# A change to a kernel

A Trainium2 kernel in raw Bass. Each change is traced through the code before it is run; then its result is given, and at the end why.

## The inputs

From the reference program:

~~~python
D_MODEL = 1024
BATCH = 1
SEQ = 256
DEPTH = 1
N_HEADS_DIL = 6
N_HEADS_MOBA = 6
N_HEADS_MEM = 4
N_HEADS_MIX = N_HEADS_DIL + N_HEADS_MOBA + N_HEADS_MEM
HEAD_DIM = D_MODEL // N_HEADS_MIX
W_DIL = N_HEADS_DIL * HEAD_DIM
W_MOBA = N_HEADS_MOBA * HEAD_DIM
W_MEM = N_HEADS_MEM * HEAD_DIM
MIX_WIDTH = W_DIL + W_MOBA + W_MEM
IN_WIDTH = 3 * W_DIL + 3 * W_MOBA + W_MEM
DIL_CONFIGS = ((128, 1), (512, 4), (2048, 16))
BAND_BLOCK = 128
MOBA_BLOCK = 256
MOBA_TOPK = 3
MOBA_QBLOCK = 128
MEM_LEN = 256
PEER_HEADS = 8
PEER_NKEYS = 128
PEER_EXPERTS = PEER_NKEYS * PEER_NKEYS
PEER_TOPK = 16
PEER_DKEY = 256
PEER_CHUNK = 128
RMS_EPS = 1e-6
NEG_INF = -1e30
DEPTH_2 = 2
CHUNK = 64
Q_BLOCK = 128
EPS = 1e-6
HEAD_DIM_2 = 64
FOX_HEADS = 8
FOX_W = FOX_HEADS * HEAD_DIM_2
SB_HEADS = 8
SB_W = SB_HEADS * HEAD_DIM_2
MLA_HEADS = 8
MLA_Q_RANK = 384
MLA_KV_RANK = 256
MLA_NOPE = 64
MLA_ROPE = 32
MLA_V = 64
MLA_W = MLA_HEADS * MLA_V
ROPE_BASE = 10000.0
N_BRANCH = 3
def setup_inputs(seed=0):
    out = dict(first_inputs(seed))
    for name, value in second_inputs(seed + 1).items():
        if name != "x":
            out[name + "_2"] = value
    return out
def setup_inputs(seed=0):
    import zlib
    import numpy as np
    out = dict(_drawn_inputs(seed))
    spreads = {}
    factors = {'qg_dil': 4.753,
     'kg_dil': 4.646,
     'qg_moba': 3.911,
     'kg_moba': 4.167,
     'qg_mem': 4.331,
     'kg_mem': 3.908,
     'g_memtok': 3.229,
     'og_dil': 3.725,
     'og_moba': 3.534,
     'og_mem': 4.26,
     'g_ffn': 2.944,
     'g_mix_2': 2.832,
     'b_ada_2': 5.403,
     'g_mla_q_2': 8.0,
     'w_mla_uq_2': 2.874,
     'g_mla_kv_2': 8.0}
    for name, (base, spread) in spreads.items():
        noise = np.random.default_rng([zlib.crc32(name.encode()), seed]).standard_normal(out[name].shape)
        drawn = base * np.exp(spread * noise) if base else spread * noise
        out[name] = jnp.asarray(drawn.astype(out[name].dtype))
    for name, factor in factors.items():
        out[name] = (out[name] * factor).astype(out[name].dtype)
    return out
~~~

## The kernel

This version passes the check below. Parts that the changes do not touch are left out, as marked.

~~~python
import math
from contextlib import ExitStack
import numpy as np
import concourse.bass as bass
from concourse import mybir
F32 = mybir.dt.float32
F32R = mybir.dt.float32r
U32 = mybir.dt.uint32
I32 = mybir.dt.int32
ALU = mybir.AluOpType
ACT = mybir.ActivationFunctionType
AX_X = mybir.AxisListType.X
P = 128
D = 1024
DC = D // P
S = 256
HD = 64
EPS = 1e-6
NEG = -1e30
SCALE = 1.0 / math.sqrt(HD)
MLA_SCALE = 96 ** -0.5
NLAYER = 2
FT = 22
NKEY = 128
LOWEST = -3.0e38
RING = 6
W_IN_QK, W_IN_V, MEM_K, MEM_V, W_OUT1, PEER_Q = 14, 8, 2, 2, 8, 16
ADA = 48
PEER_SLOTS = 2 * NKEY
S_QK = 0
S_V = S_QK + W_IN_QK
S_MEM = S_V + W_IN_V
S_OUT1 = S_MEM + MEM_K + MEM_V
S_PQ = S_OUT1 + W_OUT1
S_PEER = S_PQ + PEER_Q
S_LAYER = S_PEER + PEER_SLOTS
PEER_HALVES, FFN_HALVES = 2 * PEER_SLOTS, 6 * FT
L_F, L_FQK, L_FV, L_KR, L_QL, L_KVL, L_SQK, L_SV, L_UQ, L_UK, L_UV, L_GATE, L_WO, L_OUT, L_FFN, L_SLOTS = (
    int(x) for x in np.cumsum([0, 1, 8, 4, 2, 3, 2, 8, 4, 4, 2, 2, 24, 12, 8, 3 * FT]))
NSLOT = S_LAYER + NLAYER * L_SLOTS
assert S_LAYER % RING == 0 and L_SLOTS % RING == 0
T_QK, T_V, T_MEM, T_PQ, T_KEYS, T_TURN, T_LAYER = (
    int(x) for x in np.cumsum([0, W_IN_QK, 4, 4, PEER_Q, 8, 3]))
LT_F, LT_FQK, LT_FV, LT_KR, LT_QL, LT_KVL, LT_SQK, LT_SV, LT_UQ, LT_UK, LT_UV, LT_GATE, L_TILES = (
    int(x) for x in np.cumsum([0, 1, 8, 2, 2, 3, 2, 8, 2, 8, 4, 2, 24]))
assert L_TILES % 2 == 0
N_X, N_MEM, N_GROUP, N_PEER, N_LAYER, L_NORMS = 0, 1, 2, 5, 6, 4
LN_MIX, LN_CQ, LN_CKV, LN_FFN = range(4)
HEADS1, HEADS2, SBH = 16, 16, 8
M_OUT1, L_MIX = 8, 32
C_ONES, C_BONES, C_IDENT, C_TRI, C_CAUS, C_CHNK, C_SB01, C_SBNEG, C_IOTA, C_IOTA16, C_INV, C_KEEP = (
    int(x) for x in np.cumsum([0, 128, 128, 128, 128, 384, 384, 384, 384, 128, 16, 2]))
E_DIST, E_LOGM, E_COLS = 0, 384, 768
# ... lines 54 to 61 left out
    def rows(f):
        q = np.arange(S)[:, None]
        k = np.arange(S)[None, :]
        m = np.broadcast_to(f(q, k), (S, S))
        return np.concatenate([m[:P, :P], m[P:, :]], axis=1).astype(np.float32)
    def cols(f):
        k = np.arange(S)[:, None]
        q = np.arange(S)[None, :]
        m = np.broadcast_to(f(q, k), (S, S))
        return np.concatenate([m[:P, :], m[P:, P:]], axis=1).astype(np.float32)
# ... lines 72 to 82 left out
    def seen(q, k):
        d = q - k
        n = ((d >= 0) & (d <= 128)).astype(int) + ((d >= 0) & (d % 4 == 0)) + ((d >= 0) & (d % 16 == 0))
        return np.where(n > 0, np.log(np.maximum(n, 1)), NEG)
    early[:, E_LOGM:E_LOGM + 384] = rows(seen)
    return keep, early
def head_rows():
    sel = np.zeros((8, 8 * P), np.float32)
    for h in range(8):
        sel[h, h * P:(h + 1) * P] = 1
    return sel
SLOPES = [2.0 ** (-8.0 * n / 12) for n in range(1, 13)]
DIL_SLOPES, MOBA_SLOPES = SLOPES[0::2], SLOPES[1::2]
V_GMIX, V_GMEM, V_GQK, V_OG, V_GFFN, V_C, V_GFIN, V_B2, V_LAYER = (
    int(x) for x in np.cumsum([0, 8, 8, 16, 8, 8, 8, 8, 2]))
VL_GMIX, VL_GFFN, VL_GQ, VL_GKV, VL_BADA, VL_BF, VL_COLS = (
    int(x) for x in np.cumsum([0, 8, 8, 3, 2, 48, 1]))
VN = V_B2 + 0
VN = V_LAYER + NLAYER * VL_COLS
def build(nc, stream, consts, early, vecs, x_in, mem_in, keys_in, pos_in, cond_in, sel_in, ada_in, out):
    with ExitStack() as ctx:
        def sb(name, shape, dt=F32):
            return ctx.enter_context(nc.sbuf_tensor(name, shape, dt))
        def sem(name):
            return ctx.enter_context(nc.semaphore(name))
# ... lines 108 to 110 left out
        uT = sb("uT", [P, DC, S])
# ... lines 112 to 120 left out
        u_hi = nc.alloc_sbuf_tensor_at("u_hi", [P, DC, S], F32R, offset=sq_at)
        u_lo = nc.alloc_sbuf_tensor_at("u_lo", [P, DC, S], F32R, offset=uT_at)
# ... lines 123 to 133 left out
            def __init__(self):
                self.at = 0
            def __call__(self, *shape):
                n = int(np.prod(shape))
                v = arena[:, self.at:self.at + n]
                self.at += n
                assert self.at <= NKEY * S
                if len(shape) == 2:
                    v = v.rearrange("p (a b) -> p a b", a=shape[0])
                if len(shape) == 3:
                    v = v.rearrange("p (a b c) -> p a b c", a=shape[0], b=shape[1])
                return v
# ... lines 146 to 178 left out
        G = arena[:, :].rearrange("p (i t) -> p i t", i=NKEY)
# ... lines 180 to 201 left out
        gates = cut(24, S)
# ... lines 203 to 212 left out
        bank = [ctx.enter_context(nc.psum_tensor(f"bank{i}", [P, 512], F32)) for i in range(8)]
        ONES = cst[:, C_ONES:C_ONES + P]
        BONES = cst[:, C_BONES:C_BONES + P]
        IDENT = cst[:, C_IDENT:C_IDENT + P]
        TRI = cst[:, C_TRI:C_TRI + P]
# ... lines 218 to 231 left out
        tile_full = sem("tile_full")
# ... lines 233 to 255 left out
        usplit_ready = sem("normed_parts_ready")
# ... lines 257 to 292 left out
        def layer_col(n):
            return V_LAYER + n
        @block.sync
        def _(sp):
# ... lines 297 to 306 left out
            with sp.Fori(1, 1 + nfirst) as it:
                for s in range(RING):
                    sp.wait_ge(slot_begun, it * RING + (s + 2 - RING))
                    sp.dma_start(ring[:, s, :], stream[it * RING + s]).then_inc(loaded[s], 16)
            sp.wait_ge(mix_taken, M_OUT1)
            sp.dma_start(keysT, keys_in).then_inc(keys_loaded, 16)
            with sp.Fori(1 + nfirst, NSLOT // RING) as it:
                for s in range(RING):
                    sp.wait_ge(slot_begun, it * RING + (s + 2 - RING))
                    sp.dma_start(ring[:, s, :], stream[it * RING + s]).then_inc(loaded[s], 16)
            sp.wait_ge(fin_ready, 1)
            sp.dma_start(out, uT[:, :, :]).then_inc(stored, 16)
            sp.wait_ge(stored, 16)
        @block.tensor
        def _(pe):
            def slot(n, uses=0):
                pe.wait_ge(loaded[n % RING], (uses + (n // RING + 1)) * 16)
                return ring[:, n % RING, :]
            def free_bank(t, more=0):
                if not isinstance(more, int) or t >= 2:
                    pe.wait_ge(tile_out, more + (t - 1))
                return bank[t % 2]
            def linear(n, t, src, kc, uses=0, more=0, width=P):
                w = slot(n, uses)
                b = free_bank(t, more)
                for c in range(kc):
                    m = pe.matmul(b[0:width, 0:S], w[:, c * width:(c + 1) * width], src[:, c, :],
                                  start=c == 0, stop=c == kc - 1)
                    if c == 0:
                        m.then_inc(slot_begun, 1)
                m.then_inc(tile_full, 1)
                return m
            def tokens_major(n, t, src, kc, per, width, uses=0, more=0):
                for c in range(kc):
                    if c % per == 0:
                        w = slot(n + c // per, uses)
                    if c == 0:
                        pe.wait_ge(tile_out, more + t) if (t or not isinstance(more, int)) else None
                    for tt in range(2):
                        m = pe.matmul(bank[(t + tt) % 2][:, 0:width], src[:, c, tt * P:(tt + 1) * P],
                                      w[:, (c % per) * width:(c % per + 1) * width],
                                      start=c == 0, stop=c == kc - 1)
                        if c % per == 0 and tt == 0:
                            m.then_inc(slot_begun, 1)
                m.then_inc(tile_full, 2)
            def square_sum(k, chunks, more=0):
                pe.wait_ge(sq_ready, more + (k + 1))
                for c in range(chunks):
                    m = pe.matmul(bank[2][:, 0:S], ONES, sq[:, c, :], start=c == 0, stop=c == chunks - 1)
                m.then_inc(sum_ready, 1)
            def attention(heads, n0, pair0, kind, more=0, pmore=0):
                def c(m, v):
                    return m + v
                def scores(a):
                    pe.wait_ge(score_read, more + max(n0, n0 + a - 1)) if (a >= 2 or not isinstance(more, int)) else None
                    b = bank[2 + a % 2]
                    parts = kind(a)
                    for qt, lo, hi, col in ([(0, 0, 256, 0), (1, 0, 256, 256)] if heads[a][0]
                                            else [(0, 0, 128, 0), (1, 0, 256, 128)]):
                        for i, (lhs, rhs) in enumerate(parts):
                            m = pe.matmul(b[:, col:col + hi - lo], lhs(qt), rhs[:, lo:hi],
                                          start=i == 0, stop=i == len(parts) - 1)
                    m.then_inc(score_full, 1)
                def turn(a):
                    pe.wait_ge(prob_ready, more + n0 + a + 1)
                    if a >= 2 or not isinstance(more, int):
                        pe.wait_ge(pt_copied, more + max(n0, n0 + a - 1))
                    b, pr = bank[4 + a % 2], pr_sb[:, a % 3, :]
                    moves = ([(0, 0), (256, 128), (128, 256), (384, 384)] if heads[a][0]
                             else [(0, 0), (128, 128), (256, 256)])
                    for s, d in moves:
                        m = pe.transpose(b[:, d:d + P], pr[:, s:s + P], IDENT)
                    m.then_inc(pt_full, 1)
                def values(a):
                    full, v, h = heads[a]
                    pe.wait_ge(pt_copied, more + n0 + a + 1)
                    if a % 2 == 0 and (a >= 4 or not isinstance(pmore, int)):
                        pe.wait_ge(out_taken, pmore + max(pair0, pair0 + a // 2 - 1))
                    o = bank[6 + (a // 2) % 2][(a % 2) * HD:(a % 2 + 1) * HD, 0:S]
                    pt = pt_sb[:, a % 2, :]
                    pe.matmul(o, v[:, 0, h * HD:(h + 1) * HD], pt[:, 0:256], start=True, stop=False)
                    if full:
                        m = pe.matmul(o, v[:, 1, h * HD:(h + 1) * HD], pt[:, 256:512], start=False, stop=True)
                    else:
                        m = pe.matmul(o[:, P:S], v[:, 1, h * HD:(h + 1) * HD], pt[:, 256:384],
                                      start=False, stop=True)
                    m.then_inc(pv_full, 1)
                for a in range(len(heads) + 3):
                    if a < len(heads):
                        scores(a)
                    if 0 <= a - 2 < len(heads):
                        turn(a - 2)
                    if 0 <= a - 3:
                        values(a - 3)
# ... lines 401 to 419 left out
            def kind1(a):
                qt, kt, _, _, _, h = heads1[a]
                p0 = (h % 2) * HD
                return [(lambda q: qk[p0:p0 + HD, qt, q * P:(q + 1) * P], qk[p0:p0 + HD, kt, :])]
# ... lines 424 to 426 left out
            pe.wait_ge(og_ready, 1)
            def mix(n, j, src, kc, c0=0, uses=0, more=0, base=0):
                w = slot(n, uses)
                if j >= 2 or not isinstance(more, int):
                    pe.wait_ge(mix_taken, more + (j - 1))
                for c in range(kc):
                    m = pe.matmul(bank[4 + j % 2][:, 0:S], w[:, (c0 + c) * P:(c0 + c + 1) * P], src[:, c, :],
                                  start=c == 0, stop=c == kc - 1)
                    if c == 0 and c0 == 0:
                        m.then_inc(slot_begun, 1)
                m.then_inc(mix_full, 1)
# ... lines 438 to 445 left out
            for j in range(8):
                tt, g0 = j // 4, (j % 4) * 4
                b = free_bank(T_KEYS + j)
                for g in range(4):
                    side, h = (g0 + g) // 8, (g0 + g) % 8
                    m = pe.matmul(b[:, g * P:(g + 1) * P], qry[:, 2 * h + side, tt * P:(tt + 1) * P],
                                  keysT[:, g0 + g, :], start=True, stop=True)
                m.then_inc(tile_full, 1)
            pe.wait_ge(picks_ready, 1)
            for k in range(3):
                b = free_bank(T_TURN + k)
                for tt in range(2):
                    m = pe.transpose(b[:, tt * P:(tt + 1) * P], picks[:, k, tt, :], IDENT)
                m.then_inc(tile_full, 1)
            pe.wait_ge(tile_out, T_LAYER)
            pe.drain().then_inc(pg_full, 2)
            with pe.Fori(0, S // 8) as it:
# ... lines 463 to 469 left out
            def zero_sums():
                pe.wait_ge(acc_zero, 1)
                for b in range(4):
                    pe.matmul(bank[4 + b][:, :], act2[:, 0, 0:P], cst[:, C_IDENT:C_IDENT + 512],
                              start=True, stop=False, skip_group_check=True)
            def passes(h, before, outs, u, l, **flags):
                pe.wait_ge(lo_ready, before + (h + 1))
                for c in range(4):
                    cc = (h % 2) * 4 + c
                    hi = part_hi[:, h % 4, c * P:(c + 1) * P]
                    lo = part_lo[:, h % 4, c * P:(c + 1) * P]
                    o, first, last = outs(cc)
                    m = pe.matmul(o, hi, u(cc), start=first, stop=False, **flags)
                    if c == 0 and h % 2 == 0:
                        m.then_inc(slot_begun, 1)
                    m = pe.matmul(o, hi, l(cc), start=False, stop=False, **flags)
                    if c == 0:
                        m.then_inc(half_begun, 1)
                    m = pe.matmul(o, lo, u(cc), start=False, stop=last, **flags)
                return m
            def expert_act(i, k, turns):
                more = turns * 6
                if not isinstance(more, int) or i >= 2:
                    pe.wait_ge(gelu_done, more + i)
                for h in (2 * k, 2 * k + 1):
                    m = passes(h, turns * 24, lambda c: (bank[i % 2][:, 0:S], c == 0, c == DC - 1),
                               lambda c: u_hi[:, c, :], lambda c: u_lo[:, c, :])
                m.then_inc(a_full, 1)
            def expert_sum(i, k, turns):
                pe.wait_ge(w_ready, turns * 6 + (i + 1))
                for h in (2 * k, 2 * k + 1):
                    m = passes(h, turns * 24, lambda c: (bank[4 + c // 2][:, (c % 2) * S:(c % 2 + 1) * S], False, False),
                               lambda c: w_hi[:, i % 2, :], lambda c: w_lo[:, i % 2, :], skip_group_check=True)
                m.then_inc(y_step, 1)
            zero_sums()
            pe.wait_ge(pg_out, S // 4 + 2)
            pe.wait_ge(usplit_ready, 1)
            expert_act(0, 0, 0)
            with pe.Fori(0, (NKEY - 2) // 6) as it:
                for r in range(1, 7):
                    expert_act(r, 2 * r - 1, it)
# ... lines 511 to 515 left out
            with pe.Fori(0, NLAYER) as l:
                uses, tiles = l * (L_SLOTS // RING), l * L_TILES
                def lin(n, t, src, kc, width=P):
                    linear(S_LAYER + n, T_LAYER + t, src, kc, uses, tiles, width)
                square_sum(N_LAYER + LN_MIX, DC, l * L_NORMS)
                pe.wait_ge(u_ready, l * 2 + 4)
                lin(L_F, LT_F, uT, DC, 8)
                for j in range(8):
                    lin(L_FQK + j, LT_FQK + j, uT, DC)
                tokens_major(S_LAYER + L_FV, T_LAYER + LT_FV, uT, DC, 2, 512, uses, tiles)
                for n0, t0, k in ((L_KR, LT_KR, 2), (L_QL, LT_QL, 3), (L_KVL, LT_KVL, 2), (L_SQK, LT_SQK, 8)):
                    for j in range(k):
                        lin(n0 + j, t0 + j, uT, DC)
                tokens_major(S_LAYER + L_SV, T_LAYER + LT_SV, uT, DC, 2, 512, uses, tiles)
                square_sum(N_LAYER + LN_CQ, 3, l * L_NORMS)
                square_sum(N_LAYER + LN_CKV, 2, l * L_NORMS)
                pe.wait_ge(cq_ready, l + 1)
                for j in range(8):
                    w = slot(S_LAYER + L_UQ + j // 2, uses)
                    b = free_bank(T_LAYER + LT_UQ + j, tiles)
                    for c in range(3):
                        m = pe.matmul(b[:, 0:S], w[:, ((j % 2) * 3 + c) * P:((j % 2) * 3 + c + 1) * P], qlT[:, c, :],
                                      start=c == 0, stop=c == 2)
                        if c == 0 and j % 2 == 0:
                            m.then_inc(slot_begun, 1)
                    m.then_inc(tile_full, 1)
                for j in range(4):
                    w = slot(S_LAYER + L_UK + j // 2, uses)
                    b = free_bank(T_LAYER + LT_UK + j, tiles)
                    for c in range(2):
                        m = pe.matmul(b[:, 0:S], w[:, ((j % 2) * 2 + c) * P:((j % 2) * 2 + c + 1) * P], kvlT[:, c, :],
                                      start=c == 0, stop=c == 1)
                        if c == 0 and j % 2 == 0:
                            m.then_inc(slot_begun, 1)
                    m.then_inc(tile_full, 1)
                tokens_major(S_LAYER + L_UV, T_LAYER + LT_UV, kvlT, 2, 1, 512, uses, tiles)
                with pe.Fori(0, 24 // RING) as it:
                    for s in range(RING):
                        linear(S_LAYER + L_GATE + s, T_LAYER + LT_GATE + s, uT, DC, uses + it, tiles + it * RING)
                pe.wait_ge(cum_ready, l + 1)
                pe.wait_ge(sel_loaded, 16)
                pe.wait_ge(rot_ready, l + 1)
                def kind2(a):
                    h = a % 8
                    p0, r0 = (h % 2) * HD, (h % 4) * 32
                    if a < 8:
                        return [(lambda q: fqk[p0:p0 + HD, h // 2, q * P:(q + 1) * P], fqk[p0:p0 + HD, 4 + h // 2, :]),
                                (lambda q: sel[0:8, h * P:(h + 1) * P], ncum[0:8, 1, :])]
                    return [(lambda q: uq[p0:p0 + HD, h // 2, q * P:(q + 1) * P], ukT[p0:p0 + HD, h // 2, :]),
                            (lambda q: qrT[r0:r0 + 32, h // 4, q * P:(q + 1) * P], krT[r0:r0 + 32, 0, :])]
                attention([(False, f_v if a < 8 else m_v, a % 8) for a in range(16)], HEADS1, 8, kind2,
                          l * HEADS2, l * 12)
                def sb_z(b):
                    if b >= 2:
                        pe.wait_ge(z_copied, l * SBH + b - 1)
                    else:
                        pe.wait_ge(score_read, l * HEADS2 + HEADS1 + HEADS2)
                    p0 = (b % 2) * HD
                    q, k = sqk[p0:p0 + HD, b // 2, :], sqk[p0:p0 + HD, 4 + b // 2, :]
                    o = bank[2 + b % 2]
                    pe.matmul(o[:, 0:256], k[:, 0:P], q, start=True, stop=True)
                    pe.matmul(o[:, 256:384], k[:, P:S], q[:, P:S], start=True, stop=True).then_inc(z_full, 1)
                def sb_suffix(b):
                    pe.wait_ge(sp_ready, l * SBH + b + 1)
                    if b >= 2:
                        pe.wait_ge(ex_ready, l * SBH + b - 1)
                    o, s_ = bank[4 + b % 2], sp_sb[:, b % 3, :]
                    pe.matmul(o[:, 256:384], TRI, s_[:, 256:384], start=True, stop=True)
                    pe.matmul(o[:, 0:256], TRI, s_[:, 0:256], start=True, stop=False)
                    pe.matmul(o[:, P:S], ONES, s_[:, 256:384], start=False, stop=True).then_inc(c_full, 1)
                def sb_values(b):
                    pe.wait_ge(a_ready, l * SBH + b + 1)
                    if b % 2 == 0:
                        pe.wait_ge(out_taken, l * 12 + 8 + 8 + max(0, b // 2 - 1))
                    o = bank[6 + (b // 2) % 2][(b % 2) * HD:(b % 2 + 1) * HD, 0:S]
                    a_ = e_sb[:, b % 3, :]
                    pe.matmul(o, s_v[:, 0, b * HD:(b + 1) * HD], a_[:, 0:256], start=True, stop=False)
                    pe.matmul(o[:, P:S], s_v[:, 1, b * HD:(b + 1) * HD], a_[:, 256:384],
                              start=False, stop=True).then_inc(sbpv_full, 1)
                for b in range(SBH + 2):
                    if b < SBH:
                        sb_z(b)
                    if 0 <= b - 1 < SBH:
                        sb_suffix(b - 1)
                    if b >= 2:
                        sb_values(b - 2)
                for br in range(3):
                    if br == 0:
                        pe.wait_ge(out_taken, l * 12 + 8 + 12)
                    for j in range(8):
                        mix(S_LAYER + L_WO + br * 4 + j // 2, M_OUT1 + br * 8 + j, yT[:, br * 4:br * 4 + 4, :], 4,
                            (j % 2) * 4, uses, l * L_MIX)
                pe.wait_ge(merged_ready, l + 1)
                for j in range(8):
                    mix(S_LAYER + L_OUT + j, M_OUT1 + 24 + j, merged, DC, 0, uses, l * L_MIX)
                square_sum(N_LAYER + LN_FFN, DC, l * L_NORMS)
                pe.wait_ge(usplit_ready, l + 2)
                before = l * FFN_HALVES + PEER_HALVES
                def ffn_in(k, b, before):
                    for h in (2 * k, 2 * k + 1):
                        m = passes(h, before, lambda c: (bank[b][:, 0:S], c == 0, c == DC - 1),
                                   lambda c: u_hi[:, c, :], lambda c: u_lo[:, c, :])
                    return m
                def ffn_up(f, k, more, before):
                    if f >= 2:
                        pe.wait_ge(silu_done, more + (f - 1))
                    ffn_in(k, 2 * (f % 2), before).then_inc(g_full, 1)
                    if f >= 2:
                        pe.wait_ge(h_ready, more + (f - 1))
                    ffn_in(k + 1, 1 + 2 * (f % 2), before).then_inc(up_full, 1)
                def ffn_down(f, k, more, before):
                    pe.wait_ge(h_ready, more + (f + 1))
                    for h in (2 * k, 2 * k + 1):
                        m = passes(h, before,
                                   lambda c: (bank[4 + c // 2][:, (c % 2) * S:(c % 2 + 1) * S], False, False),
                                   lambda c: w_hi[:, f % 2, :], lambda c: w_lo[:, f % 2, :], skip_group_check=True)
                    m.then_inc(d_step, 1)
                ffn_up(0, 0, l * FT, before)
                pe.wait_ge(mix_taken, l * L_MIX + M_OUT1 + L_MIX)
                pe.wait_ge(acc_zero, l + 2)
                for b in range(4):
                    pe.matmul(bank[4 + b][:, :], wgt2[:, 1, 0:P], cst[:, C_IDENT:C_IDENT + 512],
                              start=True, stop=False, skip_group_check=True)
                ffn_up(1, 2, l * FT, before)
                ffn_down(0, 4, l * FT, before)
                with pe.Fori(0, (FT - 2) // 2) as it:
                    for r in (2, 3):
                        ffn_up(r, 3 * r - 1, l * FT + it * 2, before + it * 12)
                        ffn_down(r - 1, 3 * r + 1, l * FT + it * 2, before + it * 12)
                ffn_down(FT - 1, 3 * FT - 1, l * FT, before)
            square_sum(N_LAYER + NLAYER * L_NORMS, DC)
        @block.scalar
        def _(act):
            def evict(t, dst, more=0, func=ACT.Copy, scale=1.0, bias=0.0, width=S, rows=P, cols=None):
                act.wait_ge(tile_full, more + (t + 1))
                src = bank[t % 2][0:rows, 0:width]
                return act.activation(dst, src, func, scale=scale, bias=bias).then_inc(tile_out, 1)
            def take_root(k, width, more=0):
                act.wait_ge(sum_ready, more + (k + 1))
                act.activation(root[:, 0:S], bank[2][:, 0:S], ACT.Sqrt, scale=1.0 / width,
                               bias=small[:, 0:1]).then_inc(root_ready, 1)
            def attention(fulls, n0, more=0):
                def exps(a):
                    act.wait_ge(max_ready, more + n0 + a + 1)
                    if a >= 3 or not isinstance(more, int):
                        act.wait_ge(pt_full, more + max(n0, n0 + a - 2))
                    w = 256 if fulls[a] else 128
                    for qt in range(2):
                        lo, hi = (0, w) if qt == 0 else (w, w + 256)
                        m = act.activation(pr_sb[:, a % 3, lo:hi], sc_sb[:, a % 3, lo:hi], ACT.Exp,
                                           bias=small[:, 8 + 2 * (a % 3) + qt:9 + 2 * (a % 3) + qt],
                                           accum_out=small[:, 16 + 2 * (a % 3) + qt:17 + 2 * (a % 3) + qt])
                    m.then_inc(exp_done, 1)
                def copy(a):
                    act.wait_ge(pt_full, more + n0 + a + 1)
                    if a >= 2 or not isinstance(more, int):
                        act.wait_ge(pv_full, more + max(n0, n0 + a - 1))
                    w = 512 if fulls[a] else 384
                    act.activation(pt_sb[:, a % 2, 0:w], bank[4 + a % 2][:, 0:w], ACT.Copy).then_inc(pt_copied, 1)
                for a in range(len(fulls) + 2):
                    if a < len(fulls):
                        exps(a)
                    if a >= 2:
                        copy(a - 2)
# ... lines 680 to 720 left out
            def gelu(i, more):
                act.wait_ge(a_full, more + (i + 1))
                if not isinstance(more, int) or i >= 2:
                    act.wait_ge(w_ready, more + (i - 1))
                act.activation(act2[:, i % 2, :], bank[i % 2][:, 0:S], ACT.Gelu).then_inc(gelu_done, 1)
            def split_slot(n, k, uses, before):
                act.wait_ge(loaded[n % RING], (uses + (n // RING + 1)) * 16)
                for h in (2 * k, 2 * k + 1):
                    if h >= 4 or not isinstance(before, int):
                        act.wait_ge(half_begun, before + (h - 2))
                    act.activation(part_hi[:, h % 4, :], ring[:, n % RING, (h % 2) * 512:(h % 2 + 1) * 512],
                                   ACT.Copy).then_inc(hi_ready, 1)
            def high_parts(k, turns):
                split_slot(S_PEER + k, k, turns * 2, turns * 24)
# ... lines 735 to 741 left out
            def fetch_ada(r, it):
                act.wait_ge(ada_used, it * 6 + (r + 1))
                act.dma_start(ada_w, ada_in[it * 6 + r]).then_inc(ada_loaded, 16)
            with act.Fori(0, NLAYER * ADA // 6) as it:
                for r in range(6):
                    fetch_ada(r, it)
                    high_parts(2 * r + 4, it)
                    gelu(2 + r, it * 6)
                    high_parts(2 * r + 5, it)
            with act.Fori(NLAYER * ADA // 6, (NKEY - 2) // 6) as it:
                for r in range(6):
                    high_parts(2 * r + 4, it)
# ... lines 754 to 759 left out
            with act.Fori(0, NLAYER) as l:
                tiles = l * L_TILES
                def ev(t, dst, **kw):
                    return evict(T_LAYER + t, dst, tiles, **kw)
                take_root(N_LAYER + LN_MIX, D, l * L_NORMS)
                ev(LT_F, fb[0:8, 0, :], rows=8, func=ACT.Identity, bias=small[0:8, 1:2])
                for j in range(8):
                    ev(LT_FQK + j, fqk[:, j, :], scale=SCALE if j < 4 else 1.0)
                for tt in range(2):
                    ev(LT_FV + tt, f_v[:, tt, :], width=512)
                for j in range(2):
                    ev(LT_KR + j, kr_raw[:, j, :])
                for j in range(3):
                    ev(LT_QL + j, qlT[:, j, :])
                for j in range(2):
                    ev(LT_KVL + j, kvlT[:, j, :])
                act.activation(fb[0:8, 1, :], fb[0:8, 0, :], ACT.Abs)
                act.drain()
                act.activation(fb[0:8, 2, :], fb[0:8, 1, :], ACT.Exp, scale=-1.0)
                act.drain()
                act.activation(fb[0:8, 3, :], fb[0:8, 2, :], ACT.Ln, bias=1.0).then_inc(f_ready, 1)
                for j in range(8):
                    ev(LT_SQK + j, sqk[:, j, :], scale=SCALE if j < 4 else 1.0)
                for tt in range(2):
                    ev(LT_SV + tt, s_v[:, tt, :], width=512)
                take_root(N_LAYER + LN_CQ, 384, l * L_NORMS)
                take_root(N_LAYER + LN_CKV, 256, l * L_NORMS)
                for j in range(8):
                    ev(LT_UQ + j, uq[:, j, :], scale=MLA_SCALE)
                for j in range(4):
                    ev(LT_UK + j, ukT[:, j, :])
                for tt in range(2):
                    ev(LT_UV + tt, m_v[:, tt, :], width=512)
                with act.Fori(0, 24 // RING) as it:
                    for s in range(RING):
                        evict(T_LAYER + LT_GATE + s, gates[:, bass.ds(it * RING + s, 1), :].rearrange("p a b -> p (a b)"),
                              tiles + it * RING, func=ACT.Sigmoid)
                attention([False] * 16, HEADS1, l * HEADS2)
                def sb_logs(b):
                    act.wait_ge(abs_ready, l * SBH + b + 1)
                    e = e_sb[:, b % 3, :]
                    act.activation(e, e, ACT.Exp, scale=-1.0)
                    act.drain()
                    act.activation(e, e, ACT.Ln, bias=1.0).then_inc(ln_ready, 1)
                def sb_exp(b):
                    act.wait_ge(ex_ready, l * SBH + b + 1)
                    act.activation(e_sb[:, b % 3, :], z_sb[:, b % 3, :], ACT.Exp).then_inc(a_ready, 1)
                for b in range(SBH + 1):
                    if b < SBH:
                        sb_logs(b)
                    if b >= 1:
                        sb_exp(b - 1)
                take_root(N_LAYER + LN_FFN, D, l * L_NORMS)
                def silu(f, more):
                    act.wait_ge(g_full, more + (f + 1))
                    if f >= 2:
                        act.wait_ge(h_ready, more + (f - 1))
                    act.activation(act2[:, f % 2, :], bank[2 * (f % 2)][:, 0:S], ACT.Silu).then_inc(silu_done, 1)
                uses, before = l * (L_SLOTS // RING), l * FFN_HALVES + PEER_HALVES
                def ffn_high(k, it=0):
                    split_slot(S_LAYER + L_FFN + k, k, uses + it, before + it * 12)
                for k in range(5):
                    ffn_high(k)
                    if k in (2, 4):
                        silu(k // 2 - 1, l * FT)
                with act.Fori(0, (FT - 2) // 2) as it:
                    for r in (2, 3):
                        for k in range(3 * r - 1, 3 * r + 2):
                            ffn_high(k, it)
                        silu(r, l * FT + it * 2)
                ffn_high(3 * FT - 1)
            take_root(N_LAYER + NLAYER * L_NORMS, D)
        @block.vector
        def _(v):
            def squares(src, chunks):
                v.tensor_tensor(sq[:, 0:chunks, :], src, src, ALU.mult).then_inc(sq_ready, 1)
# ... lines 836 to 849 left out
            def attention(heads, n0, pair0, mask, dst, more=0, pmore=0):
                def top(a):
                    v.wait_ge(score_full, more + n0 + a + 1)
                    if a >= 3 or not isinstance(more, int):
                        v.wait_ge(exp_done, more + max(n0, n0 + a - 2))
                    v.memset(small[:, 63:64], 0.0)
                    full = heads[a]
                    w = 256 if full else 128
                    mx = small[:, 24 + 2 * (a % 3):26 + 2 * (a % 3)]
                    b = bank[2 + a % 2]
                    if full:
                        v.tensor_copy(sc_sb[:, a % 3, :], b[:, :])
                        m = v.tensor_reduce(mx, b[:, :].rearrange("p (q k) -> p q k", q=2), AX_X, ALU.max)
                    else:
                        for qt in range(2):
                            lo, hi = (0, w) if qt == 0 else (w, w + 256)
                            m = v.tensor_tensor_reduce(sc_sb[:, a % 3, lo:hi], b[:, lo:hi], mask(a)[:, lo:hi],
                                                       1.0, LOWEST, ALU.add, ALU.max, mx[:, qt:qt + 1])
                    m.then_inc(score_read, 1)
                    v.drain()
                    v.tensor_scalar(small[:, 8 + 2 * (a % 3):10 + 2 * (a % 3)], mx, -1.0, None, ALU.mult)\
                        .then_inc(max_ready, 1)
                def normalise(a):
                    v.wait_ge(exp_done, more + n0 + a + 1)
                    r = small[:, 32 + 2 * (a % 3):34 + 2 * (a % 3)]
                    v.reciprocal(r, small[:, 16 + 2 * (a % 3):18 + 2 * (a % 3)])
                    v.drain()
                    w = 256 if heads[a] else 128
                    for qt in range(2):
                        lo, hi = (0, w) if qt == 0 else (w, w + 256)
                        pr = pr_sb[:, a % 3, lo:hi]
                        m = v.tensor_scalar(pr, pr, r[:, qt:qt + 1], None, ALU.mult)
                    m.then_inc(prob_ready, 1)
                def take(a):
                    v.wait_ge(pv_full, more + n0 + a + 1)
                    v.tensor_copy(dst(a // 2), bank[6 + (a // 2) % 2][:, 0:S]).then_inc(out_taken, 1)
                for a in range(len(heads) + 4):
                    if a < len(heads):
                        top(a)
                    if 0 <= a - 1 < len(heads):
                        normalise(a - 1)
                    if 0 <= a - 4 < len(heads) and (a - 4) % 2:
                        take(a - 4)
# ... lines 893 to 929 left out
            def add_mix(j, more, gate):
                v.wait_ge(mix_full, more + (j + 1))
                jj = j % 8
                if gate is None:
                    return v.tensor_tensor(xT[:, jj, :], bank[4 + j % 2][:, 0:S], xT[:, jj, :], ALU.add)\
                        .then_inc(mix_taken, 1)
                return v.scalar_tensor_tensor(xT[:, jj, :], bank[4 + j % 2][:, 0:S], gate(jj), xT[:, jj, :],
                                              ALU.mult, ALU.add).then_inc(mix_taken, 1)
# ... lines 938 to 998 left out
            v.tensor_tensor(picks[:, 2, :, :].rearrange("p t (h k) -> p (t h) k", h=8), bests.rearrange("p a b c -> p (a b) c"),
                            gsum.rearrange("p a b -> p (a b)").unsqueeze(2).to_broadcast([P, 16, 16]),
                            ALU.mult).then_inc(picks_ready, 1)
            v.wait_ge(tile_out, T_LAYER)
            with v.Fori(0, S // 8) as it:
                for q in range(2):
# ... lines 1005 to 1019 left out
            v.drain()
            v.tensor_tensor(u_lo[:, :, :], uT[:, :, :], u_hi[:, :, :], ALU.subtract).then_inc(usplit_ready, 1)
            def rest_of_slot(n, k, before):
                for h in (2 * k, 2 * k + 1):
                    v.wait_ge(hi_ready, before + (h + 1))
                    v.tensor_tensor(part_lo[:, h % 4, :], ring[:, n % RING, (h % 2) * 512:(h % 2 + 1) * 512],
                                    part_hi[:, h % 4, :], ALU.subtract).then_inc(lo_ready, 1)
            def low_parts(k, turns):
                rest_of_slot(S_PEER + k, k, turns * 24)
            def weigh(i, more, gi):
                v.wait_ge(gelu_done, more + (i + 2))
                if not isinstance(more, int) or i >= 2:
                    v.wait_ge(y_step, more + (i - 1))
                v.tensor_tensor(wgt2[:, i % 2, :], act2[:, i % 2, :], gi, ALU.mult)
                v.drain()
                v.tensor_copy(w_hi[:, i % 2, :], wgt2[:, i % 2, :])
                v.drain()
                v.tensor_tensor(w_lo[:, i % 2, :], wgt2[:, i % 2, :], w_hi[:, i % 2, :], ALU.subtract)\
                    .then_inc(w_ready, 1)
# ... lines 1039 to 1075 left out
            MAGIC = 12582912.0
# ... lines 1077 to 1098 left out
            with v.Fori(0, NLAYER) as l:
                def lv(n, w=1):
                    return vec[:, bass.ds(l * VL_COLS + (V_LAYER + n), w)]
                def flat(a):
                    return a.rearrange("p a b -> p (a b)")
                def modc(n):
                    return flat(mod[:, bass.ds(l, 1), n:n + 1])
# ... lines 1106 to 1111 left out
                v.drain()
                norm(N_LAYER + LN_MIX, xT[:, :, :], lambda c: gm[:, c:c + 1], uT, DC, l * L_NORMS, u_ready,
                     lambda c: vec[:, c:c + 1])
                v.wait_ge(f_ready, l + 1)
                v.scalar_tensor_tensor(fb[0:8, 4, :], fb[0:8, 0, :], 0.0, fb[0:8, 3, :], ALU.min, ALU.subtract)
                v.drain()
                v.tensor_tensor_scan(ncum[0:8, 0, :], tab[0:8, 5, :],
# ... lines 1119 to 1121 left out
                v.wait_ge(rope_ready, 1)
                v.wait_ge(tile_out, l * L_TILES + T_LAYER + LT_KVL + 2)
                v.tensor_tensor(kr_raw[:, 0, :], kr_raw[:, 0, :], cosT[:, :], ALU.mult)
                v.tensor_tensor(kr_raw[:, 1, :], kr_raw[:, 1, :], sinT[:, :], ALU.mult)
                v.drain()
                v.tensor_tensor(krT[:, 0, :], kr_raw[:, 0, :], kr_raw[:, 1, :], ALU.add)
                norm(N_LAYER + LN_CQ, qlT, lambda c: small[:, 2 + c:3 + c], qlT, 3, l * L_NORMS)
                v.drain()
                norm(N_LAYER + LN_CKV, kvlT, lambda c: small[:, 5 + c:6 + c], kvlT, 2, l * L_NORMS, cq_ready)
                v.wait_ge(tile_out, l * L_TILES + T_LAYER + LT_UQ + 8)
                for k in range(2):
                    v.tensor_tensor(uq[:, 4 + k, :], uq[:, 4 + k, :], cosT[:, :], ALU.mult)
                    v.tensor_tensor(uq[:, 6 + k, :], uq[:, 6 + k, :], sinT[:, :], ALU.mult)
                v.drain()
                for k in range(2):
                    m = v.tensor_tensor(qrT[:, k, :], uq[:, 4 + k, :], uq[:, 6 + k, :], ALU.add)
                m.then_inc(rot_ready, 1)
                attention([False] * 16, HEADS1, 8,
                          lambda a: cst[:, C_CAUS:C_CAUS + 384] if a < 8 else cst[:, C_CHNK:C_CHNK + 384],
                          lambda p: yT[:, p, :], l * HEADS2, l * 12)
                def take_z(b):
                    v.wait_ge(z_full, l * SBH + b + 1)
                    if b >= 3:
                        v.wait_ge(sbpv_full, l * SBH + b - 2)
                    z = z_sb[:, b % 3, :]
                    v.tensor_copy(z, bank[2 + b % 2][:, 0:384]).then_inc(z_copied, 1)
                    v.drain()
                    v.scalar_tensor_tensor(e_sb[:, b % 3, :], z, -1.0, z, ALU.mult, ALU.max).then_inc(abs_ready, 1)
                def softplus(b):
                    v.wait_ge(ln_ready, l * SBH + b + 1)
                    z, s_ = z_sb[:, b % 3, :], sp_sb[:, b % 3, :]
                    if b >= 3:
                        v.wait_ge(c_full, l * SBH + b - 2)
                    v.scalar_tensor_tensor(s_, z, 0.0, e_sb[:, b % 3, :], ALU.max, ALU.add)
                    v.drain()
                    v.tensor_tensor(s_, s_, cst[:, C_SB01:C_SB01 + 384], ALU.mult)
                    v.tensor_tensor(z, z, cst[:, C_SBNEG:C_SBNEG + 384], ALU.add)
                    v.drain().then_inc(sp_ready, 1)
                def exponent(b):
                    v.wait_ge(c_full, l * SBH + b + 1)
                    z = z_sb[:, b % 3, :]
                    v.tensor_tensor(z, z, bank[4 + b % 2][:, 0:384], ALU.subtract).then_inc(ex_ready, 1)
                take_z(0)
                for b in range(SBH + 2):
# ... lines 1166 to 1175 left out
                for br in range(3):
                    for j in range(8):
                        jj = br * 8 + j
                        v.wait_ge(mix_full, l * L_MIX + M_OUT1 + jj + 1)
                        if jj == 0:
                            v.wait_ge(tile_out, l * L_TILES + T_LAYER + L_TILES)
                        dst = merged[:, j, :] if br == 0 else prod[:, 0, :]
                        v.tensor_tensor(dst, bank[4 + jj % 2][:, 0:S], gates[:, jj, :], ALU.mult).then_inc(mix_taken, 1)
                        if br:
                            v.drain()
# ... lines 1186 to 1190 left out
                v.drain()
                norm(N_LAYER + LN_FFN, xT[:, :, :], lambda c: gm[:, 8 + c:9 + c], uT, DC, l * L_NORMS, u_ready,
                     lambda c: vec[:, 24 + c:25 + c])
                v.memset(wgt2[:, 1, 0:P], 0.0)
                v.drain().then_inc(acc_zero, 1)
                v.tensor_copy(u_hi[:, :, :], uT[:, :, :])
                v.drain()
                v.tensor_tensor(u_lo[:, :, :], uT[:, :, :], u_hi[:, :, :], ALU.subtract).then_inc(usplit_ready, 1)
                def hidden(f, more):
                    v.wait_ge(up_full, more + (f + 1))
                    v.wait_ge(silu_done, more + (f + 1))
                    if f >= 2:
                        v.wait_ge(d_step, more + (f - 1))
                    v.tensor_tensor(wgt2[:, f % 2, :], bank[1 + 2 * (f % 2)][:, 0:S], act2[:, f % 2, :], ALU.mult)
                    v.drain()
                    v.tensor_copy(w_hi[:, f % 2, :], wgt2[:, f % 2, :])
                    v.drain()
                    v.tensor_tensor(w_lo[:, f % 2, :], wgt2[:, f % 2, :], w_hi[:, f % 2, :], ALU.subtract)\
                        .then_inc(h_ready, 1)
                def ffn_low(k, it=0):
                    rest_of_slot(S_LAYER + L_FFN + k, k, l * FFN_HALVES + PEER_HALVES + it * 12)
                for k in range(6):
                    ffn_low(k)
                    if k in (3, 5):
                        hidden(k // 2 - 1, l * FT)
                with v.Fori(0, (FT - 2) // 2) as it:
                    for r in (2, 3):
                        for k in range(3 * r, 3 * r + 3):
                            ffn_low(k, it)
                        hidden(r, l * FT + it * 2)
                v.wait_ge(d_step, l * FT + FT)
                for c in range(DC):
                    v.scalar_tensor_tensor(xT[:, c, :], bank[4 + c // 2][:, (c % 2) * S:(c % 2 + 1) * S],
                                           vec[:, 40 + c:41 + c], xT[:, c, :], ALU.mult, ALU.add)
                v.drain()
            norm(N_LAYER + NLAYER * L_NORMS, xT[:, :, :], lambda c: vec[:, V_GFIN + c:V_GFIN + c + 1], uT, DC, 0,
                 fin_ready)
def feature_tile(w):
    k, m = w.shape
    return w.reshape(k // P, P, m).transpose(1, 0, 2).reshape(P, -1)
def weight_stream(i):
    out = np.zeros((NSLOT, P, 1024), np.float32)
    at = [0]
    def put(block):
        out[at[0], :, :block.shape[1]] = block
        at[0] += 1
    def tiles(w, per=1):
        for j in range(0, w.shape[1], P * per):
            put(np.concatenate([feature_tile(w[:, j + t * P:j + (t + 1) * P]) for t in range(per)], axis=1))
    def chunks(w, per):
        for c in range(0, w.shape[0], P * per):
            put(feature_tile(w[c:c + P * per]))
# ... lines 1243 to 1262 left out
    for l in range(NLAYER):
# ... lines 1264 to 1268 left out
        tiles(np.tile(kr, (1, 4)))
        tiles(np.tile(np.concatenate([kr[:, 16:], kr[:, :16]], axis=1), (1, 4)))
# ... lines 1271 to 1295 left out
def columns(a):
    return a.reshape(-1, P).T
def vectors(i):
    out = np.zeros((P, VN), np.float32)
    def put(at, a):
        out[:a.shape[0], at:at + a.shape[1]] = a
# ... lines 1302 to 1304 left out
    for n, k in (("qg_dil", 3), ("kg_dil", 3), ("qg_moba", 3), ("kg_moba", 3), ("qg_mem", 2), ("kg_mem", 2)):
        put(at, np.tile(i[n][0], (k, 2)).T)
# ... lines 1307 to 1320 left out
def token_chunks(a):
    return np.ascontiguousarray(a.T.reshape(DC, P, S).transpose(1, 0, 2))
def kernel(**inputs):
# ... lines 1324 to 1342 left out
    args = [nc.dram_tensor(n, a.shape, mybir.dt.from_np(a.dtype), kind="ExternalInput").ap() for n, a in arrays.items()]
    out = nc.dram_tensor("out_dram", (P, DC, S), F32, kind="ExternalOutput").ap()
# ... lines 1345 to 1349 left out
~~~

## The check

Each version is built for the chip and then run in the instruction-level simulator with its race detector on. The run must end, and the outputs must be finite and agree with the reference within bounds. A version can fail by a data race, a semaphore race, a deadlock, NaN or inf, wrong values, a read of memory that it has not written, or a refusal by the build. The simulator fills memory that was never written with NaN and refuses most reads of bytes that still belong to an earlier tile.

## Change 1, to the kernel above

~~~diff
--- before.py
+++ after.py
@@ -34,7 +34,8 @@
 S_PQ = S_OUT1 + W_OUT1
 S_PEER = S_PQ + PEER_Q
 S_LAYER = S_PEER + PEER_SLOTS
-PEER_HALVES, FFN_HALVES = 2 * PEER_SLOTS, 6 * FT
+PEER_HALVES, GATE_HALVES, FFN_HALVES = 2 * PEER_SLOTS, 2 * 24, 6 * FT
+L_HALVES = GATE_HALVES + FFN_HALVES
 L_F, L_FQK, L_FV, L_KR, L_QL, L_KVL, L_SQK, L_SV, L_UQ, L_UK, L_UV, L_GATE, L_WO, L_OUT, L_FFN, L_SLOTS = (
     int(x) for x in np.cumsum([0, 1, 8, 4, 2, 3, 2, 8, 4, 4, 2, 2, 24, 12, 8, 3 * FT]))
 NSLOT = S_LAYER + NLAYER * L_SLOTS
@@ -549,9 +550,16 @@
                             m.then_inc(slot_begun, 1)
                     m.then_inc(tile_full, 1)
                 tokens_major(S_LAYER + L_UV, T_LAYER + LT_UV, kvlT, 2, 1, 512, uses, tiles)
+                pe.wait_ge(usplit_ready, l * 2 + 2)
+                before = l * L_HALVES + PEER_HALVES
                 with pe.Fori(0, 24 // RING) as it:
                     for s in range(RING):
-                        linear(S_LAYER + L_GATE + s, T_LAYER + LT_GATE + s, uT, DC, uses + it, tiles + it * RING)
+                        b = free_bank(T_LAYER + LT_GATE + s, tiles + it * RING)
+                        for h in (2 * s, 2 * s + 1):
+                            m = passes(h, before + it * 12,
+                                       lambda c: (b[:, 0:S], c == 0, c == DC - 1),
+                                       lambda c: u_hi[:, c, :], lambda c: u_lo[:, c, :])
+                        m.then_inc(tile_full, 1)
                 pe.wait_ge(cum_ready, l + 1)
                 pe.wait_ge(sel_loaded, 16)
                 pe.wait_ge(rot_ready, l + 1)
@@ -609,8 +617,8 @@
                 for j in range(8):
                     mix(S_LAYER + L_OUT + j, M_OUT1 + 24 + j, merged, DC, 0, uses, l * L_MIX)
                 square_sum(N_LAYER + LN_FFN, DC, l * L_NORMS)
-                pe.wait_ge(usplit_ready, l + 2)
-                before = l * FFN_HALVES + PEER_HALVES
+                pe.wait_ge(usplit_ready, l * 2 + 3)
+                before = l * L_HALVES + (PEER_HALVES + GATE_HALVES)
                 def ffn_in(k, b, before):
                     for h in (2 * k, 2 * k + 1):
                         m = passes(h, before, lambda c: (bank[b][:, 0:S], c == 0, c == DC - 1),
@@ -788,12 +796,22 @@
                     ev(LT_UQ + j, uq[:, j, :], scale=MLA_SCALE)
                 for j in range(4):
                     ev(LT_UK + j, ukT[:, j, :])
+                uses = l * (L_SLOTS // RING)
+                def gate_high(k, it=0):
+                    split_slot(S_LAYER + L_GATE + k, k, uses + it, l * L_HALVES + PEER_HALVES + it * 12)
+                gate_high(0)
                 for tt in range(2):
                     ev(LT_UV + tt, m_v[:, tt, :], width=512)
-                with act.Fori(0, 24 // RING) as it:
+                gate_high(1)
+                with act.Fori(0, 24 // RING - 1) as it:
                     for s in range(RING):
+                        gate_high(s + 2, it)
                         evict(T_LAYER + LT_GATE + s, gates[:, bass.ds(it * RING + s, 1), :].rearrange("p a b -> p (a b)"),
                               tiles + it * RING, func=ACT.Sigmoid)
+                for j in range(24 - RING, 24):
+                    if j + 2 < 24:
+                        gate_high(j + 2)
+                    ev(LT_GATE + j, gates[:, j, :], func=ACT.Sigmoid)
                 attention([False] * 16, HEADS1, l * HEADS2)
                 def sb_logs(b):
                     act.wait_ge(abs_ready, l * SBH + b + 1)
@@ -815,7 +833,7 @@
                     if f >= 2:
                         act.wait_ge(h_ready, more + (f - 1))
                     act.activation(act2[:, f % 2, :], bank[2 * (f % 2)][:, 0:S], ACT.Silu).then_inc(silu_done, 1)
-                uses, before = l * (L_SLOTS // RING), l * FFN_HALVES + PEER_HALVES
+                before = l * L_HALVES + (PEER_HALVES + GATE_HALVES)
                 def ffn_high(k, it=0):
                     split_slot(S_LAYER + L_FFN + k, k, uses + it, before + it * 12)
                 for k in range(5):
@@ -1136,6 +1154,12 @@
                 for k in range(2):
                     m = v.tensor_tensor(qrT[:, k, :], uq[:, 4 + k, :], uq[:, 6 + k, :], ALU.add)
                 m.then_inc(rot_ready, 1)
+                v.tensor_copy(u_hi[:, :, :], uT[:, :, :])
+                v.drain()
+                v.tensor_tensor(u_lo[:, :, :], uT[:, :, :], u_hi[:, :, :], ALU.subtract).then_inc(usplit_ready, 1)
+                with v.Fori(0, 24 // RING) as it:
+                    for s in range(RING):
+                        rest_of_slot(S_LAYER + L_GATE + s, s, l * L_HALVES + PEER_HALVES + it * 12)
                 attention([False] * 16, HEADS1, 8,
                           lambda a: cst[:, C_CAUS:C_CAUS + 384] if a < 8 else cst[:, C_CHNK:C_CHNK + 384],
                           lambda p: yT[:, p, :], l * HEADS2, l * 12)
@@ -1208,7 +1232,7 @@
                     v.tensor_tensor(w_lo[:, f % 2, :], wgt2[:, f % 2, :], w_hi[:, f % 2, :], ALU.subtract)\
                         .then_inc(h_ready, 1)
                 def ffn_low(k, it=0):
-                    rest_of_slot(S_LAYER + L_FFN + k, k, l * FFN_HALVES + PEER_HALVES + it * 12)
+                    rest_of_slot(S_LAYER + L_FFN + k, k, l * L_HALVES + (PEER_HALVES + GATE_HALVES) + it * 12)
                 for k in range(6):
                     ffn_low(k)
                     if k in (3, 5):
~~~

### Trace

1. The diff, hunk by hunk.
 - Constants: `GATE_HALVES = 48` and `L_HALVES = 48 + 132 = 180`.
 - PE gates: the `linear` loop becomes `passes` on `part_hi`/`part_lo` and `u_hi`/`u_lo` into banks 0/1, with waits on `usplit_ready`, `lo_ready` and `tile_out`, and increments of `slot_begun`, `half_begun` and `tile_full`.
 - PE FFN: a new `usplit_ready` target and a new `before`.
 - ACT gates: `gate_high` interleaved with the evictions; the last six tiles are unrolled; `uses` moves up.
 - ACT FFN: new `before`.
 - V: split of `uT` into `u_hi`/`u_lo`, then 24 slots of low parts.
 - V FFN: new base.

2. Numbers. The cumsum gives L_UQ=32, L_UK=36, L_UV=38, L_GATE=40, L_WO=64, L_FFN=84, L_SLOTS=150. Tiles: T_LAYER=49, LT_UQ=28, LT_UK=36, LT_UV=40, LT_GATE=42, L_TILES=66. PEER_HALVES is 512. S_LAYER is 306, a multiple of 6.

3. Does the split destroy something still needed? `u_lo` sits at `uT_at`, so the subtract overwrites `uT`. The last PE reader of `uT` before the gates is the `L_SV` `tokens_major`. V has waited `tile_out >= l*L_TILES + T_LAYER + LT_UQ + 8`, and every UQ tile follows SV on PE; matmuls complete in program order. After the gates no printed line reads `uT` until the LN_FFN `norm` rewrites it. V reaches that only after `tile_out` covers all 66 tiles, so the gate reads of `u_lo` are over.

4. `u_hi` sits at `sq_at`. The last `sq` reads are `square_sum(N_LAYER + LN_CKV, ...)`, also before UQ on PE, so the same wait covers them. The next `sq` write is LN_FFN's squares, behind the same full-tile wait. In V, `tensor_copy`, `drain`, subtract orders the write of `u_hi` before its read. PE reads both after `usplit_ready`.

5. `usplit_ready` values. The expert phase leaves 1. Layer 0: gates make 2, FFN makes 3. Layer 1: 4 and 5. PE waits `l*2 + 2` = 2, 4 and `l*2 + 3` = 3, 5. Only V increments it. The counts agree.

6. Half counts. Gates in layer 0 cover halves 512..559, from base `l*180 + 512`. FFN base is `l*180 + 560`, covering 560..691. Layer 1 gates start at 692 = 180 + 512. PE, ACT and V use the same three bases. PE and V run 4 trips of 12 halves, 48. ACT runs gate_high(0), gate_high(1), three trips of k=2..7 with `it*12`, then k=20..23. Trip 0 gives slots 2..7, trip 1 gives 8..13, trip 2 gives 14..19, and the unrolled part 20..23: each slot once, in order.

7. Ring index and use count on ACT. For k=7, it=2, n = 306+47 = 353, index 5, use n//6 + 1 + it = 61. The absolute slot 306+40+19 = 365 has 365//6+1 = 61 and index 5. For k=20, n=366, index 0, use 62, with it=0. Both right. V reads `ring[:, n % RING]` with n constant modulo 6 across trips, after `hi_ready`, which follows ACT's `loaded` wait.

8. Can a part buffer be overwritten early? `split_slot` waits `half_begun >= before + (h-2)`, so local half h-3 has completed a matmul, and half h-4, the former user of `h % 4`, is finished. At h=0 in layer 0 this asks 510, already reached. Since 12, 48 and 132 are multiples of 4, the buffer index continues across trips and phases. `part_lo[h % 4]` is covered because V waits for that half's `hi_ready`.

9. Can SP overwrite a ring slot that ACT or V still reads? Slot n loads after slot n-5 has begun. Gate slot 6 replaces gate slot 0 once gate slot 1 has issued its first matmul; that matmul waited `lo_ready >= before + 3`, so halves 0 and 1 were read by both. The last gate slot is replaced after the first `L_WO` matmul, later still. `slot_begun` rises once per slot, at `c == 0 and h % 2 == 0`, as `linear` did.

10. Is there a cycle between ACT and PE? gate_high(0) precedes the UV evictions. Gate slot 40 needs slot 35 begun; ACT has already evicted UQ and UK, so slot 37 is begun. Its half waits concern older halves. gate_high(1) needs only older or h=0 progress: h=3 asks half 0 begun, and PE's gate 0 asks `tile_out` of UV0, evicted by then. gate_high(2), h=5, asks half 2 begun, which is tile 1; its `free_bank` asks `tile_out >= tiles + 49 + 42`, UV1 out. That holds. In general h=2s+5 asks tile s+1 begun, needing tile s-1 evicted, and the eviction comes one turn earlier. At s=22, 23 there is no further split. No cycle there.

11. V in the cycle: its split needs UQ evicted, which needs nothing from the gates. PE waits for `usplit_ready` only after UV is issued. V then runs 24 slots on `hi_ready` alone, and its attention `top` needs scores that PE makes after the gates. PE needs nothing else from V inside the gates. This closes too.

12. PSUM and flags. The output is `b[:, 0:S]`; `cc == 0` occurs only at the even half and carries start, and `cc == 7` stop. `free_bank` still protects the two banks. Tile parity matches: `it*6` and 66l are even. The last matmul of `passes` is the `lo` one at c=3 with no earlier increment, so `tile_full` rises once per tile, to 24.

13. Layout and arithmetic. A gate slot is 8 chunks of 128 columns as `linear` read it; half h%2 takes columns 512 each and `u(cc)` matches `(h%2)*4 + c`. Three products hi·u_hi, hi·u_lo, lo·u_hi omit only lo·lo, the scheme the FFN uses. Operand types and engines are the FFN's.

14. Do `part_hi`/`part_lo` share bytes with something live at the gates, such as `uq`, `s_v` or `ncum`? Their allocation is in left-out lines. They are live in the expert phase beside `G`, which spans the whole arena, so they should not be in it. Other sharing cannot be settled from the printed lines.

15. Weighing. Riskiest is the in-place write of `u_lo` over `uT` in mid-layer; `v.wait_ge(tile_out, ... LT_UQ + 8)` closes it. Counts, slots and the ACT/PE interleave all close. The residual doubt is the unseen placement of the part buffers. The forecast is a pass.

Verdict before the run: it passes the check (chance of passing: 87 in 100).

### Result

The version passed the check.

## Why change 1 passed

A near version deadlocked:

~~~text
DeadlockException: Deadlock detected!
simulate(): machine quiescent with 7 timeline(s) still parked — deadlock:
  Core 0: ACT waits for PE, PE waits for ACT.
  The program has branches, so an instruction said to be still to come may never run.
  Core 0: ACT is stuck at I-4209 (Activation, kernel.py:738): half_slot_begun (Sem140) is 512 and must be >= 513. PE I-2011 (Matmult, kernel.py:486) would add 1, but comes 2 instructions after I-7154, where PE is stuck; 35 more instructions would add to it.
[cut]
~~~

From that version to this one:

~~~diff
--- before.py
+++ after.py
@@ -552,9 +552,10 @@
                 tokens_major(S_LAYER + L_UV, T_LAYER + LT_UV, kvlT, 2, 1, 512, uses, tiles)
                 pe.wait_ge(usplit_ready, l * 2 + 2)
+                before = l * L_HALVES + PEER_HALVES
                 with pe.Fori(0, 24 // RING) as it:
                     for s in range(RING):
                         b = free_bank(T_LAYER + LT_GATE + s, tiles + it * RING)
                         for h in (2 * s, 2 * s + 1):
-                            m = passes(h, l * L_HALVES + it * 12 + PEER_HALVES,
+                            m = passes(h, before + it * 12,
                                        lambda c: (b[:, 0:S], c == 0, c == DC - 1),
                                        lambda c: u_hi[:, c, :], lambda c: u_lo[:, c, :])
@@ -798,9 +799,9 @@
                 uses = l * (L_SLOTS // RING)
                 def gate_high(k, it=0):
-                    split_slot(S_LAYER + L_GATE + k, k, uses + it, l * L_HALVES + it * 12 + PEER_HALVES)
+                    split_slot(S_LAYER + L_GATE + k, k, uses + it, l * L_HALVES + PEER_HALVES + it * 12)
                 gate_high(0)
-                gate_high(1)
                 for tt in range(2):
                     ev(LT_UV + tt, m_v[:, tt, :], width=512)
+                gate_high(1)
                 with act.Fori(0, 24 // RING - 1) as it:
                     for s in range(RING):
@@ -1159,5 +1160,5 @@
                 with v.Fori(0, 24 // RING) as it:
                     for s in range(RING):
-                        rest_of_slot(S_LAYER + L_GATE + s, s, l * L_HALVES + it * 12 + PEER_HALVES)
+                        rest_of_slot(S_LAYER + L_GATE + s, s, l * L_HALVES + PEER_HALVES + it * 12)
                 attention([False] * 16, HEADS1, 8,
                           lambda a: cst[:, C_CAUS:C_CAUS + 384] if a < 8 else cst[:, C_CHNK:C_CHNK + 384],
~~~

The easiest place to break was the order of ACT's new split work against its evictions. ACT runs one in-order stream, and `split_slot` makes half `h` wait for `half_begun >= before + (h - 2)`. In layer 0, `gate_high(1)` covers halves 2 and 3, so h=3 needs 512 + 1 = 513. That means PE must already have begun gate half 0.

Before that half PE runs `free_bank(T_LAYER + LT_GATE + s, ...)`. At s=0 this is `tile_out >= 49 + 42 - 1 = 90`, so the first UV tile must be evicted.

The near version put `gate_high(1)` before the two `ev(LT_UV + tt, ...)` calls. Only 89 tiles were out, so PE could not begin half 0 and ACT could not reach the eviction. The message shows this: `half_slot_begun` is 512 and must be >= 513, with ACT and PE waiting on each other. I-7154 is likely the `free_bank` wait, since PE waits for ACT and ACT raises `tile_out`; its instruction text is not printed.

In the passing version both UV evictions come first and bring `tile_out` to 91. `gate_high(1)` then follows safely. Later, `gate_high(s+2)` needs gate tile s+1 begun, whose bank needs tile s-1 out, evicted one turn earlier. The rule comes from the kernel's own waits, and the message confirms it. The regrouped sums in the other differing lines have equal values.

The trace in hindsight. Step 10 decided it: it places the UV0 eviction before `gate_high(1)`, and its general relation for s is right.

Step 11 is false in "PE needs nothing else from V inside the gates": `passes` also waits for `lo_ready, before + (h+1)`, 48 halves per layer, each raised by V's `rest_of_slot`. No cycle follows, because those low parts need `hi_ready`, which the ACT order supplies.

Step 14 rested on left-out allocation lines, as did the link in step 4 between `sq_at` and `sq`; the line that puts `u_hi` at `sq_at` is printed. The result settles both doubts for the simulator's checks. It settles nothing about the chip.

To carry over. When an engine that evicts PSUM tiles also takes on producing matmul operands, write out, for each operand wait, which eviction the matmul behind it needs, and check that this eviction stands earlier in the same stream.
